# A change to a kernel

A Trainium2 kernel in Tile. Each change is traced through the code before it is run; then its result is given, and at the end why.

## The inputs

From the reference program:

~~~python
D_MODEL = 1024
BATCH = 1
SEQ = 512
DEPTH = 1
DEC_BATCH = 1
DEC_SEQ = 1024
PAST_LEN = 128
D_MIX = D_MODEL
D_ATTN = D_MIX // 2
D_POOL = D_MIX - D_ATTN
HEAD_DIM = 64
N_HEADS = D_ATTN // HEAD_DIM
N_KV_HEADS = 2
GROUP = N_HEADS // N_KV_HEADS
D_Q = N_HEADS * HEAD_DIM
D_KV = N_KV_HEADS * HEAD_DIM
POOL_WINDOWS = (2, 4, 8, 16)
N_POOL_GROUPS = len(POOL_WINDOWS)
POOL_GROUP_DIM = D_POOL // N_POOL_GROUPS
D_IN = D_Q + 2 * D_KV + D_POOL
D_FF = 4 * D_MODEL
GRID_W = 64
ROPE_THETA = 10000.0
Q_BLOCK = 128
EPS = 1e-6
N_MOD = 6
kernel_name = "hymba_attn_pool_encoder"
_first_inputs = setup_inputs
_drawn_inputs = setup_inputs
def setup_inputs(seed: int = 0) -> dict:
    key = jax.random.key(seed)
    ks = jax.random.split(key, 20)
    f32 = jnp.float32
    def nrm(k, shape, scale):
        return jax.random.normal(k, shape, f32) * scale
    def gain(k, shape):
        return 1.0 + 0.02 * jax.random.normal(k, shape, f32)
    return {
        "x_prompt": nrm(ks[0], (BATCH, SEQ, D_MODEL), 1.0),
        "x_sample": nrm(ks[1], (DEC_BATCH, DEC_SEQ, D_MODEL), 1.0),
        "c_prompt": nrm(ks[2], (BATCH, D_MODEL), 1.0),
        "c_sample": nrm(ks[3], (DEC_BATCH, D_MODEL), 1.0),
        "w_ada": nrm(ks[4], (DEPTH, D_MODEL, N_MOD * D_MODEL), 0.5 * D_MODEL ** -0.5),
        "b_ada": nrm(ks[5], (DEPTH, N_MOD * D_MODEL), 0.01),
        "g_pre_mix": gain(ks[6], (DEPTH, D_MODEL)),
        "g_post_mix": gain(ks[7], (DEPTH, D_MODEL)),
        "g_pre_mlp": gain(ks[8], (DEPTH, D_MODEL)),
        "g_post_mlp": gain(ks[9], (DEPTH, D_MODEL)),
        "w_in": nrm(ks[10], (DEPTH, D_MODEL, D_IN), D_MODEL ** -0.5),
        "g_q": gain(ks[11], (DEPTH, HEAD_DIM)),
        "g_k": gain(ks[12], (DEPTH, HEAD_DIM)),
        "w_pool": nrm(ks[13], (DEPTH, N_POOL_GROUPS, POOL_GROUP_DIM, POOL_GROUP_DIM), POOL_GROUP_DIM ** -0.5),
        "pool_scale": gain(ks[14], (DEPTH, D_POOL)),
        "w_out": nrm(ks[15], (DEPTH, D_MIX, D_MODEL), D_MIX ** -0.5),
        "w_ff1": nrm(ks[16], (DEPTH, D_MODEL, D_FF), D_MODEL ** -0.5),
        "w_ff2": nrm(ks[17], (DEPTH, D_FF, D_MODEL), D_FF ** -0.5),
    }
def setup_inputs(seed=0):
    import zlib
    import numpy as np
    out = dict(_first_inputs(seed))
    spreads = {}
    factors = {'b_ada': 3.901,
     'g_pre_mix': 8.0,
     'g_post_mix': 23.143,
     'g_pre_mlp': 98.729,
     'g_post_mlp': 105.773,
     'g_q': 118.64,
     'g_k': 121.396,
     'pool_scale': 68.161}
    for name, (base, spread) in spreads.items():
        noise = np.random.default_rng([zlib.crc32(name.encode()), seed]).standard_normal(out[name].shape)
        drawn = base * np.exp(spread * noise) if base else spread * noise
        out[name] = __import__('jax').numpy.asarray(drawn.astype(out[name].dtype))
    for name, factor in factors.items():
        out[name] = (out[name] * factor).astype(out[name].dtype)
    return out
def setup_inputs(seed=0):
    import zlib
    import numpy as np
    out = dict(_drawn_inputs(seed))
    spreads = {}
    factors = {'g_pre_mlp': 2.675, 'g_post_mlp': 2.771, 'g_q': 8.0, 'g_k': 8.0}
    for name, (base, spread) in spreads.items():
        noise = np.random.default_rng([zlib.crc32(name.encode()), seed]).standard_normal(out[name].shape)
        drawn = base * np.exp(spread * noise) if base else spread * noise
        out[name] = __import__('jax').numpy.asarray(drawn.astype(out[name].dtype))
    for name, factor in factors.items():
        out[name] = (out[name] * factor).astype(out[name].dtype)
    return out
~~~

## The kernel

This version passes the check below.

~~~python
from contextlib import ExitStack
import concourse.bass as bass
import concourse.tile as tile
from concourse import mybir
from concourse._compat import with_exitstack
F32 = mybir.dt.float32
F32R = mybir.dt.float32r
I32 = mybir.dt.int32
BF16 = mybir.dt.bfloat16
AF = mybir.ActivationFunctionType
AL = mybir.AluOpType
AX = mybir.AxisListType
PSUM = bass.MemoryType.PSUM
KB = 8
NFB = 32
EPS = 1e-6
MAGIC = float(0x5F3759DF)
V_GPM, V_GQM, V_GPL, V_GQL, V_PS, V_B, V_C = 0, 8, 16, 24, 32, 36, 84
NV = 100
def weave(fg, bgs):
    credit = [0.0] * len(bgs)
    for _ in fg:
        for i, (bg, rate) in enumerate(bgs):
            credit[i] += rate
            while credit[i] >= 1.0:
                credit[i] -= 1.0
                next(bg, None)
def drain(g):
    for _ in g:
        pass
def chain(*gs):
    for g in gs:
        yield from g
@with_exitstack
def hymba_encoder_layer(ctx, tc, xp, xs, ns_, vec, gqk, rope, edge, ident_in, w_ada_c,
                        w_in_k, w_in, w_pool, w_out, w_ff1, w_ff2, yp, ys):
    nc = tc.nc
    T = {0: 512, 1: 1024}
    NH = {0: 1, 1: 2}
    X = {0: xp, 1: xs}
    Y = {0: yp, 1: ys}
    def open_pool(name, bufs=1, **kw):
        g = tc.tile_pool(name=name, bufs=bufs, reuse_waits="tile", **kw)
        p = g.__enter__()
        return p, (lambda: g.__exit__(None, None, None))
    def open_each(prefix, n, **kw):
        ps = [open_pool(f"{prefix}{i}", **kw) for i in range(n)]
        def close():
            for _, c in reversed(ps):
                c()
        return [p for p, _ in ps], close
    const = ctx.enter_context(tc.tile_pool(name="const", bufs=1))
    rpool = ctx.enter_context(tc.tile_pool(name="rpool", bufs=2))
    st_p = ctx.enter_context(tc.tile_pool(name="stats", bufs=2))
    dram = ctx.enter_context(tc.tile_pool(name="dram", bufs=1, space=bass.MemoryType.DRAM))
    ps_mm = ctx.enter_context(tc.tile_pool(name="ps_mm", bufs=2, space=PSUM))
    ps_s = ctx.enter_context(tc.tile_pool(name="ps_s", bufs=1, space=PSUM))
    ps_t = ctx.enter_context(tc.tile_pool(name="ps_t", bufs=2, space=PSUM))
    ps_x = ctx.enter_context(tc.tile_pool(name="ps_x", bufs=1, space=PSUM))
    ps_m = ctx.enter_context(tc.tile_pool(name="ps_m", bufs=1, space=PSUM))
    q_d = {c: dram.tile([4, 64, 2, 2, T[c]], F32, name=f"q_d{c}") for c in (0, 1)}
    a_d = {c: dram.tile([4, 2, 2, 64, T[c]], F32, name=f"a_d{c}") for c in (0, 1)}
    p_d = {c: dram.tile([4, 128, T[c]], F32, name=f"p_d{c}") for c in (0, 1)}
    x1_d = {c: dram.tile([8, 128, T[c]], F32, name=f"x1_d{c}") for c in (0, 1)}
    dma = nc.sync.dma_start
    put = nc.scalar.dma_start
    vt = const.tile([128, NV], F32, name="vt")
    dma(vt, vec)
    ident = const.tile([128, 128], F32, name="ident")
    dma(ident, ident_in)
    ones = const.tile([128, 128], F32, name="ones")
    nc.vector.memset(ones, 1.0)
    mod = const.tile([128, 48, 2], F32, name="mod")
    a_mix = const.tile([128, KB, 2], F32, name="a_mix")
    a_mlp = const.tile([128, KB, 2], F32, name="a_mlp")
    gg_mix = const.tile([128, KB, 2], F32, name="gg_mix")
    gg_mlp = const.tile([128, KB, 2], F32, name="gg_mlp")
    edge_t = const.tile([128, 4, 2, 8], F32, name="edge_t")
    wp = const.tile([128, 4, 128], F32, name="wp")
    def bvec(off, n):
        return vt[:, off:off + n].unsqueeze(2).to_broadcast([128, n, 2])
    sc = const.tile([128, 2, KB], F32, name="sc")
    cvt = vt[:, V_C:V_C + 16].rearrange("p (c k) -> p c k", c=2)
    nc.scalar.activation(out=sc, in_=cvt, func=AF.Exp, scale=-1.0)
    nc.vector.tensor_scalar(sc, sc, 1.0, None, op0=AL.add)
    nc.vector.reciprocal(sc, sc)
    nc.vector.tensor_tensor(sc, sc, cvt, AL.mult)
    def load_raw(src, n=1024):
        r = rpool.tile([128, 1024], F32, tag="raw", name="raw")
        dma(r[:, :n], src)
        return r
    wp_ = [None]
    def load_w(src, n=1024, dst=None):
        r = load_raw(src, n)
        if dst is None:
            fh, fl = (wp_[0].tile([128, 1024], F32R, tag=t, name=t)[:, :n] for t in ("wh", "wl"))
        else:
            fh, fl = dst()
        nc.scalar.activation(out=fh, in_=r[:, :n], func=AF.Copy)
        nc.vector.tensor_tensor(fl, r[:, :n], fh.bitcast(F32), AL.subtract)
        return tuple(f.rearrange("p (k m) -> p k m", m=128) for f in (fh, fl))
    w_seq = []
    w_ready = []
    AHEAD = 2
    def next_w():
        while w_seq and len(w_ready) < AHEAD + 1:
            w_ready.append(load_w(*w_seq.pop(0)))
        return w_ready.pop(0)
    def mm_tile():
        return ps_mm.tile([128, 512], F32, tag="mm", name="mm")
    def block(ps, wh, wl, acts, ks=range(KB)):
        for i, k in enumerate(ks):
            ah, al = acts[k]
            nc.tensor.matmul(ps, lhsT=wh[:, k, :], rhs=ah, start=(i == 0), stop=False)
            nc.tensor.matmul(ps, lhsT=wh[:, k, :], rhs=al, start=False, stop=False)
            nc.tensor.matmul(ps, lhsT=wl[:, k, :], rhs=ah, start=False, stop=(i == len(ks) - 1))
            if i % 2 or i == len(ks) - 1:
                yield
    def rsqrt_small(out, ms, shape, pool, tag):
        t = pool.tile(shape, F32, tag=tag + "t", name="rs_t")
        nc.vector.tensor_scalar(out.bitcast(I32), ms.bitcast(I32), -0.5, MAGIC, op0=AL.mult, op1=AL.add)
        for _ in range(3):
            nc.vector.tensor_tensor(t, out, out, AL.mult)
            nc.vector.scalar_tensor_tensor(t, t, -0.5, ms, op0=AL.mult, op1=AL.mult)
            nc.vector.scalar_tensor_tensor(out, t, 1.5, out, op0=AL.add, op1=AL.mult)
    def norm_bc(ms, n=4):
        rs = st_p.tile([128, n], F32, tag="nv_rs", name="nv_rs")
        rsqrt_small(rs, ms, [128, n], st_p, "nv")
        r = ps_m.tile([128, n * 128], F32, tag="m", name="nv_r")
        for j in range(n):
            nc.tensor.matmul(r[:, j * 128:(j + 1) * 128], lhsT=rs[:, j:j + 1].to_broadcast([128, 128]),
                             rhs=ident, start=True, stop=True)
        rt = st_p.tile([128, n * 128], F32, tag="nv_R", name="nv_R")
        nc.scalar.activation(out=rt, in_=r, func=AF.Copy)
        return rt
    def square_sums(m, sq, first, last):
        n = m.shape[1]
        for j in range(n):
            nc.tensor.matmul(m[:, j, :], lhsT=sq[:, j * 128:(j + 1) * 128], rhs=ones[:, 0:m.shape[2]],
                             start=first and j == 0, stop=last and j == n - 1)
    def sums_tile(n=4):
        return ps_m.tile([128, n, 128], F32, tag="m", name="nv_m")
    def norm_sums(m):
        n = m.shape[1]
        ms = st_p.tile([128, n], F32, tag="nv_ms", name="nv_ms")
        nc.vector.tensor_scalar(ms, m[:, :, 0], 1.0 / 1024.0, EPS, op0=AL.mult, op1=AL.add)
        return norm_bc(ms, n)
    def norm_vec(sqs):
        m = sums_tile(sqs[0].shape[1] // 128)
        for i, sq in enumerate(sqs):
            square_sums(m, sq, i == 0, i == len(sqs) - 1)
        return norm_sums(m)
    def sumsq_add(ss, src, m, eng):
        sq = ss if m == 0 else st_p.tile([128, 512], F32, tag="sq", name="sq")[:, :src.shape[-1]]
        nc.scalar.activation(out=sq, in_=src, func=AF.Square)
        if 0 < m < KB - 1:
            eng.tensor_tensor(ss, ss, sq, AL.add)
        return sq
    def modulate(xt, R, a, sh, hh, hl):
        nc.vector.tensor_tensor(xt, xt, R, AL.mult)
        nc.scalar.activation(out=xt, in_=xt, func=AF.Identity, bias=sh, scale=a)
        nc.scalar.activation(out=hh, in_=xt, func=AF.Copy)
        nc.vector.tensor_tensor(hl, xt, hh.bitcast(F32), AL.subtract)
    def gemv_part(c, jb, r, cb, out):
        return nc.vector.tensor_tensor_reduce(out=out, in0=r, in1=cb, op0=AL.mult, op1=AL.add,
                                              scale=1.0, scalar=0.0, accum_out=mod[:, jb, c:c + 1])
    def mod_mix(c, k):
        mc = mod[:, k:k + 9:8, c]
        nc.vector.tensor_tensor(mc, mc, vt[:, V_B + k:V_B + k + 9:8], AL.add)
        nc.vector.scalar_tensor_tensor(a_mix[:, k, c:c + 1], mod[:, 8 + k, c:c + 1], 1.0,
                                       vt[:, V_GPM + k:V_GPM + k + 1], op0=AL.add, op1=AL.mult)
    def gemv_cols(c, cb, lo=16, hi=48, pool=None):
        for jb in range(lo, hi):
            if pool is None:
                r = load_raw(w_ada_c[jb])
            else:
                r = pool.tile([128, 1024], F32, tag="g", name="g", bufs=1)
                dma(r, w_ada_c[jb])
            ins = gemv_part(c, jb, r, cb, r)
            if pool is not None:
                tc.keep_in_program_order(ins)
            if jb % 8 == 7:
                j0 = jb - 7
                mc = mod[:, j0:j0 + 8, c]
                nc.vector.tensor_tensor(mc, mc, vt[:, V_B + j0:V_B + j0 + 8], AL.add)
                if j0 == 16:
                    nc.vector.tensor_tensor(gg_mix[:, :, c], mc, vt[:, V_GQM:V_GQM + 8], AL.mult)
                if j0 == 32:
                    nc.vector.scalar_tensor_tensor(a_mlp[:, :, c], mc, 1.0, vt[:, V_GPL:V_GPL + 8],
                                                   op0=AL.add, op1=AL.mult)
                if j0 == 40:
                    nc.vector.tensor_tensor(gg_mlp[:, :, c], mc, vt[:, V_GQL:V_GQL + 8], AL.mult)
            yield
    def make_cb(c, cb):
        for hf in range(2):
            m = ps_m.tile([128, 512], F32, tag="m", name="cbm")
            for k in range(4):
                kb = hf * 4 + k
                nc.tensor.matmul(m[:, k * 128:(k + 1) * 128],
                                 lhsT=sc[:, c, kb:kb + 1].to_broadcast([128, 128]), rhs=ident,
                                 start=True, stop=True)
            nc.scalar.activation(out=cb[:, hf * 512:(hf + 1) * 512], in_=m, func=AF.Copy)
    attc, attc_close = open_pool("attc", side="right")
    inp, inp_close = open_pool("inp", side="right")
    attp, attp_close = open_pool("attp", side="right")
    pq, pq_close = open_pool("pq", side="right")
    pa, pa_close = open_pool("pa")
    pb, pb_close = open_pool("pb")
    pc, pc_close = open_each("pc", 3)
    pd, pd_close = open_pool("pd")
    ac = {0: attp, 1: attc}
    vst = {c: ac[c].tile([128, T[c] // 128, 2, 2, 64], F32R, name=f"vst{c}") for c in (1, 0)}
    kst = {c: ac[c].tile([128, 2, T[c]], F32, name=f"kst{c}") for c in (1, 0)}
    cb0 = inp.tile([128, 1024], F32, name="cb0")
    tabs = inp.tile([128, 4, 8, 64], F32, name="tabs")
    def tmp(name, tag):
        return inp.tile([128, 512], F32, tag=tag, name=name, bufs=1 if tag == "ub" else 2)
    def setup_rest():
        dma(edge_t, edge)
        dma(wp.rearrange("p g d -> p (g d)"), w_pool)
        gt = tmp("gt", "y")
        dma(gt[:, 0:128], gqk.partition_broadcast(128))
        nc.vector.tensor_scalar(gt[:, 0:64], gt[:, 0:64], 0.125, None, op0=AL.mult)
        cst = tmp("cs", "t2")
        dma(cst, rope)
        cs = cst.rearrange("p (a b d) -> p a b d", a=2, b=8)
        def gb(lo):
            return gt[:, lo:lo + 32].unsqueeze(1).to_broadcast([128, 8, 32])
        for qk in range(2):
            o = 64 * qk
            nc.gpsimd.tensor_tensor(tabs[:, 2 * qk, :, 0:32], cs[:, 0], gb(o), AL.mult)
            nc.gpsimd.tensor_tensor(tabs[:, 2 * qk, :, 32:64], cs[:, 0], gb(o + 32), AL.mult)
            nc.gpsimd.tensor_scalar(tabs[:, 2 * qk + 1, :, 0:32], cs[:, 1], -1.0, None, op0=AL.mult)
            nc.gpsimd.tensor_tensor(tabs[:, 2 * qk + 1, :, 0:32], tabs[:, 2 * qk + 1, :, 0:32], gb(o + 32), AL.mult)
            nc.gpsimd.tensor_tensor(tabs[:, 2 * qk + 1, :, 32:64], cs[:, 1], gb(o), AL.mult)
    R_t = {}
    h_t = {}
    n_post = [0]
    s2 = ps_s.tile([128, 1024], F32, tag="s", name="s2")
    def pre_norm(hf):
        ms = st_p.tile([128, 4], F32, tag="pn_ms", name="pn_ms")
        for j in range(4):
            x = raw_tile()
            dma(x, ns_[hf * 4 + j])
            nc.scalar.activation(out=x, in_=x, func=AF.Square, accum_out=ms[:, j:j + 1])
            yield
        nc.vector.tensor_scalar(ms, ms, 1.0 / 1024.0, EPS, op0=AL.mult, op1=AL.add)
        R_t[1, hf] = norm_bc(ms)
        yield
    def raw_tile():
        return rpool.tile([128, 1024], F32, tag="raw", name="raw")
    def make_h(c, hf, pool):
        R = R_t[c, hf]
        for k in range(KB):
            hh = pool[k].tile([128, 512], F32R, name=f"hh{hf}_{k}")
            hl = pool[k].tile([128, 512], F32R, name=f"hl{hf}_{k}")
            if k % 2 == 0:
                x2 = raw_tile().rearrange("p (k t) -> p k t", k=2)
                dma(x2, X[c][k:k + 2, :, hf * 512:(hf + 1) * 512].rearrange("k p t -> p k t"))
            modulate(x2[:, k % 2], R, a_mix[:, k, c:c + 1], mod[:, k, c:c + 1], hh, hl)
            h_t[c, hf, k] = (hh, hl)
            yield
    def evac(ps, t=None):
        t = st_p.tile([128, 512], F32, tag="ss", name="xT") if t is None else t
        nc.scalar.activation(out=t, in_=ps, func=AF.Copy)
        return t
    def natural(xT, pool=None, tag="t", out=None):
        t = (pool or ps_t).tile([128, 512], F32, tag=tag, name="nat") if out is None else out
        for j in range(4):
            nc.tensor.transpose(t[:, j * 128:(j + 1) * 128], xT[:, j * 128:(j + 1) * 128], ident)
        return t
    def qk_post(c, hf, xT, blk):
        is_q = blk < 4
        n_post[0] += 1
        t = natural(xT, ps_m, "m") if n_post[0] % 2 else natural(xT, out=s2[:, 512:1024])
        yield
        sq = st_p.tile([128, 512], F32, tag="sq", name="sqh")
        nc.scalar.activation(out=sq, in_=t, func=AF.Square)
        ms = st_p.tile([128, 8], F32, tag="qms", name="qms")
        nc.vector.tensor_reduce(ms, sq.rearrange("p (g d) -> p g d", d=64), AX.X, AL.add)
        nc.vector.tensor_scalar(ms, ms, 1.0 / 64.0, EPS, op0=AL.mult, op1=AL.add)
        rs = st_p.tile([128, 8], F32, tag="qrs", name="qrs")
        rsqrt_small(rs, ms, [128, 8], st_p, "q")
        yield
        y = tmp("y", "y")
        nc.vector.tensor_tensor(y.rearrange("p (g d) -> p g d", d=64), t.rearrange("p (g d) -> p g d", d=64),
                                rs.unsqueeze(2).to_broadcast([128, 8, 64]), AL.mult)
        b0 = hf * 4
        tC = tabs[:, 0 if is_q else 2, b0:b0 + 4, :].unsqueeze(2).to_broadcast([128, 4, 2, 64])
        tS = tabs[:, 1 if is_q else 3, b0:b0 + 4, :].unsqueeze(2).to_broadcast([128, 4, 2, 64])
        t2 = tmp("t2", "t2")
        y4, b4 = (z.rearrange("p (j h d) -> p j h d", j=4, h=2) for z in (y, t2))
        nc.vector.tensor_tensor(b4[:, :, :, 0:32], y4[:, :, :, 32:64], tS[:, :, :, 0:32], AL.mult)
        nc.vector.tensor_tensor(b4[:, :, :, 32:64], y4[:, :, :, 0:32], tS[:, :, :, 32:64], AL.mult)
        nc.vector.tensor_tensor(y4, y4, tC, AL.mult)
        nc.vector.tensor_tensor(y, y, t2, AL.add)
        yield
        tt = natural(y)
        hl = inp.tile([128, 2, 512], F32R, tag="rh", name="rh", bufs=2)
        nc.scalar.activation(out=hl[:, 0], in_=tt, func=AF.Copy)
        nc.vector.tensor_tensor(hl[:, 1], tt, hl[:, 0].bitcast(F32), AL.subtract)
        sl = slice(hf * 512, (hf + 1) * 512)
        if is_q:
            for h in range(2):
                put(q_d[c][blk, :, h, :, sl], hl[h * 64:h * 64 + 64].bitcast(F32))
        else:
            for p in range(2):
                for h in range(2):
                    put(kst[c][p * 64:p * 64 + 64, h, sl], hl[h * 64:h * 64 + 64, p].bitcast(F32))
        yield
    def v_post(c, hf, xT):
        t = natural(xT)
        tv = t.rearrange("p (j h d) -> p j h d", j=4, h=2)
        vh = vst[c][:, hf * 4:hf * 4 + 4, :, 0, :]
        vl = vst[c][:, hf * 4:hf * 4 + 4, :, 1, :]
        nc.scalar.activation(out=vh, in_=tv, func=AF.Copy)
        nc.vector.tensor_tensor(vl, tv, vh.bitcast(F32), AL.subtract)
        yield
    u_t = {}
    def u_evac(c, hf, ps, g):
        n = T[c]
        if hf == 0:
            u = pq.tile([128, 8 + 512 + 8], F32, name=f"up{g}") if c == 0 else \
                inp.tile([128, 8 + 1024 + 8], F32, tag="u", name="u", bufs=1)
            nc.gpsimd.memset(u[:, 0:8], 0.0)
            nc.gpsimd.memset(u[:, 8 + n:16 + n], 0.0)
            u_t[c, g] = u
        nc.scalar.activation(out=u_t[c, g][:, 8 + hf * 512:8 + (hf + 1) * 512], in_=ps, func=AF.Copy)
    def u_post(c, g):
        u = u_t[c, g]
        w = 2 << g
        hw = w // 2
        for f in range(NH[c]):
            t0 = f * 512
            cur, off, width, step = u, 8 + t0 - hw, 512 + w - 1, 1
            for lv in range(g + 1):
                width -= step
                nx = inp.tile([128, 528], F32, tag=f"pl{lv % 2}", name="pl", bufs=1)
                (nc.gpsimd if c and lv == 0 else nc.vector).tensor_tensor(nx[:, :width], cur[:, off:off + width],
                                                              cur[:, off + step:off + step + width], AL.add)
                cur, off = nx, 0
                step *= 2
                yield
            mx = tmp("mx", "ub")
            uc = u[:, 8 + t0:8 + t0 + 512]
            nc.vector.scalar_tensor_tensor(mx, cur[:, :512], 1.0 / w, uc, op0=AL.mult, op1=AL.subtract)
            if f == 0:
                nc.vector.tensor_tensor(mx[:, 0:hw], cur[:, 0:hw], edge_t[:, g, 0, 0:hw], AL.mult)
                nc.vector.tensor_tensor(mx[:, 0:hw], mx[:, 0:hw], uc[:, 0:hw], AL.subtract)
            if f == NH[c] - 1 and hw > 1:
                e0 = 512 - (hw - 1)
                nc.vector.tensor_tensor(mx[:, e0:512], cur[:, e0:512], edge_t[:, g, 1, 0:hw - 1], AL.mult)
                nc.vector.tensor_tensor(mx[:, e0:512], mx[:, e0:512], uc[:, e0:512], AL.subtract)
            for _ in range(1 + 2 * c):
                yield
            pp = ps_t.tile([128, 512], F32, tag="t", name="pp")
            nc.tensor.matmul(pp, lhsT=wp[:, g, :], rhs=mx, start=True, stop=True)
            po = st_p.tile([128, 512], F32, tag="sq", name="po")
            nc.scalar.activation(out=po, in_=pp, func=AF.Copy, scale=vt[:, V_PS + g:V_PS + g + 1])
            put(p_d[c][g, :, t0:t0 + 512], po)
            yield
    STRIPES = (4, 5, 0, 1, 2, 3, 6, 7, 8, 9)
    def in_proj_p():
        pss = [mm_tile() for _ in range(2)]
        pss += [ps_t.tile([128, 512], F32, tag="t", name="tb") for _ in range(2)]
        pss += [s2[:, 0:512], s2[:, 512:1024], ps_x.tile([128, 512], F32, tag="x", name="xb")]
        hp = []
        ss = st_p.tile([128, 512], F32, tag="ss", name="ss")
        for k in range(KB):
            t = pd.tile([128, 512], F32, name=f"hp{k}")
            dma(t, xp[k])
            hp.append(t)
        for k in range(KB):
            if k == 0:
                nc.scalar.activation(out=ss, in_=hp[k], func=AF.Square)
            else:
                sq = st_p.tile([128, 512], F32, tag="sq", name="sq")
                nc.scalar.activation(out=sq, in_=hp[k], func=AF.Square)
                nc.vector.tensor_tensor(ss, ss, sq, AL.add)
        R = norm_vec([ss])
        make_cb(0, cb0)
        make_cb(1, cb1)
        for k in range(KB):
            g = []
            for jb in (k, 8 + k):
                r = pa.tile([128, 1024], F32, tag="ga", name="ga", bufs=5)
                dma(r, w_ada_c[jb])
                junk = inp.tile([128, 1024], BF16, tag="u", name="junk", bufs=1)
                gemv_part(0, jb, r, cb0, junk)
                g.append((jb, r))
            w = pb.tile([128, 7, 128], F32, name=f"pw{k}")
            dma(w.rearrange("p b m -> p (b m)"), w_in_k[k])
            mod_mix(0, k)
            nc.vector.tensor_tensor(hp[k], hp[k], R, AL.mult)
            nc.scalar.activation(out=hp[k], in_=hp[k], func=AF.Identity, bias=mod[:, k, 0:1], scale=a_mix[:, k, 0:1])
            for i in range(7):
                nc.tensor.matmul(pss[i], lhsT=w[:, i, :], rhs=hp[k], start=(k == 0), stop=(k == KB - 1))
                yield
            for jb, r in g:
                gemv_part(1, jb, r, cb1, r)
            mod_mix(1, k)
        xs_ = {}
        for i in (2, 3, 0, 4, 5, 1):
            xs_[STRIPES[i]] = evac(pss[i], pq.tile([128, 512], F32, name=f"xp{i}"))
        u_evac(0, 0, pss[6], 0)
        yield
        posts.append(qk_post(0, 0, xs_[4], 4))
        posts.append(qk_post(0, 0, xs_[0], 0))
        posts.append(v_post(0, 0, xs_[5]))
        posts.append(u_post(0, 0))
        rp = run_posts()
        for g in range(1, 4):
            w = pc[g - 1].tile([128, 8, 128], F32, name=f"pu{g}")
            dma(w, w_in[6 + g].rearrange("p k m -> p (k m)"))
            ps = mm_tile()
            for k in range(KB):
                nc.tensor.matmul(ps, lhsT=w[:, k, :], rhs=hp[k], start=(k == 0), stop=(k == KB - 1))
                if k % 2:
                    next(rp, None)
                yield
            u_evac(0, 0, ps, g)
            posts.append(u_post(0, g))
        for b in (1, 2, 3):
            posts.append(qk_post(0, 0, xs_[b], b))
        for _ in rp:
            yield
    S_IN = (4, 5, 9, 0, 8, 1, 7, 2, 6, 3)
    def in_proj_s():
        pend, pend_u = [], []
        ws = {}
        for blk, hf in [(b, f) for f in range(2) for b in S_IN[:3]] + [(b, f) for b in S_IN[3:] for f in range(2)]:
            if hf == 0:
                ws[blk] = next_w()
            wh, wl = ws[blk]
            ps = mm_tile()
            for _ in block(ps, wh, wl, [h_t[1, hf, k] for k in range(KB)]):
                for q in (pend, pend_u, pend_u):
                    if q and next(q[0], 1) == 1:
                        q.pop(0)
                yield
            if blk < 5:
                pend.append(qk_post(1, hf, evac(ps), blk))
            elif blk == 5:
                pend.append(v_post(1, hf, evac(ps)))
            else:
                while pend_u and hf == 0:
                    drain(pend_u.pop(0))
                u_evac(1, hf, ps, blk - 6)
                if hf == 1:
                    pend_u.append(u_post(1, blk - 6))
        while pend or pend_u:
            for q in (pend, pend_u):
                if q and next(q[0], 1) == 1:
                    q.pop(0)
            yield
    def attention(c, pool):
        n = T[c]
        nkb = n // 128
        ns = n // 512
        units = [(qb, j) for j in range(4) for qb in range(nkb)]
        state = {}
        def qk(u, h):
            qb, j = units[u]
            kv = j // 2
            if h == 0:
                qc = 1
                if qb % qc == 0:
                    q2 = pool.tile([128, 2, 2, qc * 128], F32, tag="q", name="q", bufs=2)
                    for dup in range(2):
                        dma(q2[dup * 64:dup * 64 + 64],
                                            q_d[c][j, :, :, :, qb * 128:(qb + qc) * 128])
                    state["q"] = q2
                q = state["q"][:, :, :, qb % qc * 128:qb % qc * 128 + 128].bitcast(F32R)
                ph = pool.tile([128, nkb, 2, 128], F32R, tag="ph", name="ph", bufs=2)
                pl = pool.tile([128, nkb, 2, 128], F32R, tag="pl", name="pl", bufs=2)
                state[u] = {"q": q, "ph": ph, "pl": pl}
            q = state[u]["q"]
            s = ps_s.tile([128, 1024], F32, tag="s", name="s") if c else s2
            for f in range(ns):
                for p in range(2):
                    nc.tensor.matmul(s[:, f * 512:(f + 1) * 512], lhsT=q[:, h, p, :],
                                     rhs=kst[c][:, kv, f * 512:(f + 1) * 512].bitcast(F32R),
                                     start=(p == 0), stop=(p == 1))
            mx = st_p.tile([128, 1], F32, tag="amx", name="amx", bufs=3)
            den = st_p.tile([128, 1], F32, tag="aden", name="aden", bufs=3)
            nc.vector.tensor_reduce(mx, s[:, :n], AX.X, AL.max, negate=True)
            pr = pool.tile([128, n], F32, tag="p", name="p", bufs=3)
            nc.scalar.activation(out=pr, in_=s[:, :n], func=AF.Exp, bias=mx, accum_out=den)
            nc.vector.reciprocal(den, den)
            if h == 0:
                nc.scalar.activation(out=pr, in_=pr, func=AF.Copy, scale=den)
            else:
                nc.vector.tensor_scalar(pr, pr, den, None, op0=AL.mult)
            state[u][h] = pr
        def tr(u, h, f):
            pr = state[u][h]
            t = ps_t.tile([128, 4, 128], F32, tag="t", name="pT")
            for k in range(4):
                nc.tensor.transpose(t[:, k, :], pr[:, (4 * f + k) * 128:(4 * f + k + 1) * 128], ident)
            hi = state[u]["ph"][:, 4 * f:4 * f + 4, h, :]
            lo = state[u]["pl"][:, 4 * f:4 * f + 4, h, :]
            nc.scalar.activation(out=hi, in_=t, func=AF.Copy)
            nc.vector.tensor_tensor(lo, t, hi.bitcast(F32), AL.subtract)
        def pv(u):
            qb, j = units[u]
            kv = j // 2
            st = state.pop(u)
            x = ps_x.tile([128, 2, 128], F32, tag="x", name="x")
            for k in range(nkb):
                v = vst[c][:, k, kv].rearrange("p a d -> p (a d)")
                nc.tensor.matmul(x, lhsT=v, rhs=st["ph"][:, k], start=(k == 0), stop=False)
                nc.tensor.matmul(x, lhsT=v, rhs=st["pl"][:, k], start=False, stop=(k == nkb - 1))
                if k % 4 == 3:
                    yield
            ao = pool.tile([128, 2, 128], F32, tag="ao", name="ao", bufs=2)
            nc.scalar.activation(out=ao, in_=x, func=AF.Copy)
            put(a_d[c][j].rearrange("h p d t -> (p d) h t")[:, :, qb * 128:(qb + 1) * 128], ao)
        nu = len(units)
        for i in range(2 * nu + 3):
            if i < 2 * nu:
                qk(i // 2, i % 2)
                yield
            if 1 <= i <= 2 * nu:
                for f in range(ns):
                    tr((i - 1) // 2, (i - 1) % 2, f)
                    yield
            if i >= 3 and i % 2 == 1:
                yield from pv((i - 3) // 2)
    ss_t = {}
    acc = {}
    hb = {}
    ring = [[], 0]
    land_ = [None, 0]
    def land():
        return land_[0].tile([128, 512], F32, tag="x", name="x", bufs=land_[1])
    def pair():
        pools, n = ring
        ring[1] += 1
        n %= sum(b for _, b in pools)
        for i, (pool, b) in enumerate(pools):
            if n < b:
                return tuple(pool.tile([128, 512], F32R, tag=f"f{t}{i}", name=f"f{t}", bufs=b) for t in "hl")
            n -= b
    def hi_lo(c, hf):
        return [(t[:, 0], t[:, 1]) for t in hb[c, hf]]
    def out_proj(c, hf):
        sl = slice(hf * 512, (hf + 1) * 512)
        acts = {}
        for k in (4, 5, 6, 7, 0, 1, 2, 3):
            if k < 4:
                if k < 2:
                    r, r2 = acc[c, hf][2 * k:2 * k + 2]
                else:
                    t = raw_tile()
                    r, r2 = t[:, 0:512], t[:, 512:1024]
                for p, z in enumerate((r, r2)):
                    for h in range(2):
                        dma(z[h * 64:h * 64 + 64], a_d[c][k, h, p, :, sl])
                nc.gpsimd.tensor_tensor(r, r, r2, AL.add)
            else:
                r = acc[c, hf][k]
                dma(r, p_d[c][k - 4, :, sl])
            hh, hl = pair()
            nc.scalar.activation(out=hh, in_=r, func=AF.Copy)
            nc.vector.tensor_tensor(hl, r, hh.bitcast(F32), AL.subtract)
            acts[k] = (hh, hl)
        yield
        ss = st_p.tile([128, 512], F32, tag="ss", name="ss")
        for m in range(KB):
            wh, wl = next_w()
            ps = mm_tile()
            yield from block(ps, wh, wl, acts, ks=(4, 5, 6, 7, 0, 1, 2, 3))
            nc.scalar.activation(out=acc[c, hf][m], in_=ps, func=AF.Copy)
            sq = sumsq_add(ss, acc[c, hf][m], m, nc.gpsimd)
        ss_t[c, hf] = ss, sq
    def out_post(c, hf):
        sl = slice(hf * 512, (hf + 1) * 512)
        R = norm_vec(ss_t[c, hf])
        yield
        sqs = []
        if c == 0:
            sums = sums_tile()
        else:
            ss = st_p.tile([128, 512], F32, tag="ss", name="ss2")
        for m in range(KB):
            mx = acc[c, hf][m]
            xt = land()
            dma(xt, X[c][m, :, sl])
            nc.vector.scalar_tensor_tensor(mx, mx, gg_mix[:, m, c:c + 1], R, op0=AL.mult, op1=AL.mult)
            (nc.gpsimd if m % 2 and c == 0 else nc.vector).tensor_tensor(mx, mx, xt, AL.add)
            put(x1_d[c][m, :, sl], mx)
            if c == 0:
                nc.scalar.activation(out=xt, in_=mx, func=AF.Square)
                sqs.append(xt)
                if m > 1:
                    square_sums(sums, sqs[m - 2], m == 2, False)
            else:
                sq = sumsq_add(ss, mx, m, nc.gpsimd)
            yield
        if c == 0:
            for m in (KB - 2, KB - 1):
                square_sums(sums, sqs[m], False, m == KB - 1)
            R2 = norm_sums(sums)
        else:
            R2 = norm_vec([ss, sq])
        yield
        for m, (hh, hl) in enumerate(hi_lo(c, hf)):
            modulate(acc[c, hf][m], R2, a_mlp[:, m, c:c + 1], mod[:, 24 + m, c:c + 1], hh, hl)
            yield
    def ffn_ops(c, groups, split):
        allh = [(hf, 0, 512) for hf in range(NH[c])]
        ops = []
        g0 = done = 0
        def ff1(fb, hfs):
            ops.append(((w_ff1[fb],), fb, None, hfs))
        for gi, G in enumerate(groups):
            first, last = gi == 0, gi == len(groups) - 1
            if first and split:
                for h in allh:
                    for fb in range(G):
                        ff1(fb, [h])
                done = G
            while done < min(g0 + G + 1, NFB):
                ff1(done, allh)
                done += 1
            if last and split:
                for h in allh[:-1] + [(NH[c] - 1, 0, 256), (NH[c] - 1, 256, 256)]:
                    for m in range(KB):
                        w = None
                        if h[0] == 0:
                            w = (w_ff2[m, :, g0:g0 + G, :], G * 128) + \
                                ((lambda m=m: tuple(hb[c, 0][m][:, i, :G * 128] for i in range(2)),) if m > 2 else ())
                        ops.append((w, None, (m, g0, G, first, last), [h]))
            else:
                for m in range(KB):
                    ops.append(((w_ff2[m, :, g0:g0 + G, :], G * 128), None, (m, g0, G, first, last), allh))
            g0 += G
        return ops
    def ffn(c, pool, ops, fin, last_group):
        f_t = {}
        kept = {}
        for w, fb, cols, hfs in ops:
            if w is None:
                wh, wl = kept[cols[0]]
            else:
                wh, wl = next_w()
            for hf, t0, n in hfs:
                ps = mm_tile()[:, :n]
                if fb is not None:
                    yield from block(ps, wh, wl, hi_lo(c, hf))
                    r = land() if c == 0 else pool.tile([128, 512], F32, tag="r", name="r", bufs=2)
                    fh, fl = pair()
                    nc.scalar.activation(out=r, in_=ps, func=AF.Relu)
                    nc.scalar.activation(out=fh, in_=r, func=AF.Square)
                    nc.gpsimd.tensor_tensor(r, r, r, AL.mult)
                    nc.vector.tensor_tensor(fl, r, fh.bitcast(F32), AL.subtract)
                    f_t[fb, hf] = (fh, fl)
                    continue
                m, g0, G, first, last = cols
                if last and (m, hf) == (0, 0):
                    last_group()
                sl = slice(t0, t0 + n)
                a = acc[c, hf][m][:, sl]
                yield from block(ps, wh, wl, [tuple(f[:, sl] for f in f_t[g0 + i, hf]) for i in range(G)], range(G))
                if first:
                    nc.scalar.activation(out=a, in_=ps, func=AF.Copy)
                else:
                    nc.vector.tensor_tensor(a, a, ps, AL.add)
                if last:
                    kept[m] = wh, wl
                    if m == 0 and t0 == 0:
                        ss_t[c, hf] = st_p.tile([128, 512], F32, tag="ss", name="ssf")
                    ss = ss_t[c, hf][:, sl]
                    sq = sumsq_add(ss, a, m, nc.vector)
                    if m == KB - 1:
                        fin((c, hf, [ss, sq], t0, n))
    def finish(c, hf, sqs, t0=0, n=512, lands=4):
        sl = slice(hf * 512 + t0, hf * 512 + t0 + n)
        g = 512 // n
        steps = range(0, KB, g)
        xts = {}
        def load(m):
            xts[m] = land()
            dma(xts[m].rearrange("p (m t) -> p m t", m=g), x1_d[c][m:m + g, :, sl].rearrange("m p t -> p m t"))
        for m in steps[:lands]:
            load(m)
        R = norm_vec(sqs)
        yield
        for m in steps:
            if m not in xts:
                load(m)
            for i in range(g):
                a = acc[c, hf][m + i][:, t0:t0 + n]
                xt = xts[m][:, i * n:i * n + n]
                out = a if g == 1 else xt
                gg = gg_mlp[:, m + i, c:c + 1]
                if (m + i) % (2 if g == 1 else 3) == 1:
                    nc.scalar.activation(out=a, in_=a, func=AF.Copy, scale=gg)
                    nc.gpsimd.tensor_tensor(a, a, R, AL.mult)
                    nc.gpsimd.tensor_tensor(out, a, xt, AL.add)
                else:
                    nc.vector.scalar_tensor_tensor(a, a, gg, R, op0=AL.mult, op1=AL.mult)
                    nc.vector.tensor_tensor(out, a, xt, AL.add)
                yield
                yield
            dma(Y[c][m:m + g, :, sl].rearrange("m p t -> p m t"),
                (a if g == 1 else xts[m]).rearrange("p (m t) -> p m t", m=g))
    posts = []
    def run_posts():
        while posts:
            for _ in posts.pop(0):
                yield
    cb1 = pa.tile([128, 1024], F32, name="cb1")
    ip = in_proj_p()
    for _ in range(20):
        next(ip)
    setup_rest()
    weave(ip, [(chain(pre_norm(0), pre_norm(1)), 0.32)])
    for z in (pd_close, pc_close, pb_close, pa_close):
        z()
    pq_close()
    wpool = ctx.enter_context(tc.tile_pool(name="wpool", bufs=3, reuse_waits="tile"))
    wp_[0] = wpool
    hs0, hs0_close = open_each("hs0", KB)
    hs1, hs1_close = open_each("hs1", KB)
    drain(make_h(1, 0, hs0))
    w_seq += [(w_in[b],) for b in S_IN]
    w_seq += [(w_out[m],) for m in range(KB)]
    p_ops = ffn_ops(0, [7, 7, 6, 6, 6], False)
    w_seq += [op[0] for op in p_ops]
    w_seq += [(w_out[m],) for _ in range(2) for m in range(KB)]
    s_ops = ffn_ops(1, [5, 5, 5, 5, 4, 4, 4], True)
    w_seq += [op[0] for op in s_ops if op[0]]
    for _ in range(3):
        w_ready.append(load_w(*w_seq.pop(0)))
    drain(make_h(1, 1, hs1))
    att0, att0_close = open_pool("att0", side="right")
    bg = attention(0, att0)
    gv = gemv_cols(0, cb0, 16, 40, inp)
    gv = chain([0] * 6, gv)
    bg = chain([0] * 6, bg)
    weave(in_proj_s(), [(bg, 1.2), (gv, 0.3)])
    drain(bg)
    drain(gv)
    att0_close()
    attp_close()
    inp_close()
    hs1_close()
    hs0_close()
    def hb_tiles(pools, name):
        return [p.tile([128, 2, 512], F32R, name=f"{name}{i}") for i, p in enumerate(pools)]
    def acc_tiles(pools, name):
        return [p.tile([128, 512], F32, name=f"{name}{i}") for i, p in enumerate(pools)]
    ea, ea_close = open_each("ea", KB)
    eb, eb_close = open_each("eb", KB)
    hb[0, 0] = hb[1, 1] = hb_tiles(ea, "hA")
    acc[0, 0] = acc[1, 1] = acc_tiles(eb, "accA")
    f0, f0_close = open_pool("f0")
    ring[:] = [(f0, 8)], 0
    land_[:] = f0, 4
    att1, att1_close = open_pool("att1", side="right")
    bg = attention(1, att1)
    cb = f0.tile([128, 1024], F32, name="cb")
    weave(out_proj(0, 0), [(bg, 0.5)])
    def gemv_rest():
        make_cb(0, cb)
        yield from gemv_cols(0, cb, 40)
        make_cb(1, cb)
        yield from gemv_cols(1, cb)
    gv = gemv_rest()
    fin = []
    weave(out_post(0, 0), [(bg, 1.5)])
    weave(ffn(0, f0, p_ops, fin.append, lambda: None), [(bg, 1.0), (gv, 0.2)])
    drain(bg)
    drain(gv)
    att1_close()
    attc_close()
    f0_close()
    fa, fa_close = open_pool("fa", side="right")
    ed, ed_close = open_each("ed", KB, side="right")
    fb, fb_close = open_pool("fb", side="right")
    ec, ec_close = open_each("ec", KB)
    f1, f1_close = open_pool("f1")
    hb[1, 0] = hb_tiles(ec, "hB")
    acc[1, 0] = acc_tiles(ed, "accB")
    ring[:] = [(fa, 8), (fb, 4)], 0
    land_[:] = f1, 4
    weave(out_proj(1, 0), [(finish(*fin.pop()), 0.7)])
    weave(out_proj(1, 1), [(out_post(1, 0), 0.7)])
    op = out_post(1, 1)
    fin = []
    right = [fb_close]
    def last_group():
        right.pop()()
        fx, fx_close = open_pool("fx", side="right")
        right.append(fx_close)
        land_[:] = fx, 8
    def finished(a):
        fin.append(finish(*a, lands=8))
    for _ in chain(ffn(1, f1, s_ops, finished, last_group), [0]):
        next(op, None)
        if fin and next(fin[0], 1) == 1:
            fin.pop(0)
    drain(op)
    for f in fin:
        drain(f)
    for z in (f1_close, ec_close, right[0], ed_close, fa_close, eb_close, ea_close):
        z()
_ORDER = ["xp", "xs", "ns_", "vec", "gqk", "rope", "edge", "ident", "w_ada_c", "w_in_k", "w_in", "w_pool",
          "w_out", "w_ff1", "w_ff2"]
def _layout(i):
    import numpy as np
    def a(name):
        return np.asarray(i[name])
    def cols(v):
        return v.reshape(-1, 128).T
    def xt(v):
        return v[0].T.reshape(8, 128, -1)
    def stat(w):
        k, m = w.shape
        return w.reshape(k // 128, 128, m // 128, 128).transpose(2, 1, 0, 3)
    w_ada = a("w_ada")[0]
    w_in = a("w_in")[0]
    rows = (np.arange(1024) // 64).astype(np.float32)
    colp = (np.arange(1024) % 64).astype(np.float32)
    inv = (np.float32(1.0) / (np.float32(10000.0) ** (np.arange(16, dtype=np.float32) / np.float32(16)))).astype(np.float32)
    ang = np.concatenate([rows[:, None] * inv, colp[:, None] * inv], axis=1).astype(np.float32)
    rope = np.stack([np.cos(ang), np.sin(ang)]).astype(np.float32).reshape(2, 8, 128, 32).transpose(2, 0, 1, 3)
    edge = np.ones((128, 4, 2, 8), np.float32)
    for g in range(4):
        hw = 1 << g
        for t in range(hw):
            edge[:, g, 0, t] = np.float32(1.0) / np.float32(t + hw)
        for t in range(hw - 1):
            edge[:, g, 1, t] = np.float32(1.0) / np.float32(2 * hw - 1 - t)
    out = {
        "xp": xt(a("x_prompt")), "xs": xt(a("x_sample")),
        "ns_": a("x_sample")[0].reshape(8, 128, 1024),
        "vec": np.concatenate([cols(a(n)[0]) for n in ("g_pre_mix", "g_post_mix", "g_pre_mlp", "g_post_mlp",
                                                       "pool_scale", "b_ada", )]
                              + [cols(a("c_prompt")[0]), cols(a("c_sample")[0])], axis=1),
        "gqk": np.concatenate([a("g_q")[0], a("g_k")[0]]).reshape(1, 128)[0],
        "rope": rope.reshape(128, 512), "edge": edge, "ident": np.eye(128, dtype=np.float32),
        "w_ada_c": w_ada.T.reshape(48, 128, 1024),
        "w_in_k": w_in[:, np.concatenate([np.arange(128) + 128 * b for b in (4, 5, 0, 1, 2, 3, 6)])]
        .reshape(8, 128, 896),
        "w_in": stat(w_in), "w_pool": a("w_pool")[0].transpose(1, 0, 2).reshape(128, 512),
        "w_out": stat(a("w_out")[0]), "w_ff1": stat(a("w_ff1")[0]), "w_ff2": stat(a("w_ff2")[0]),
    }
    return {k: np.ascontiguousarray(v) for k, v in out.items()}
def kernel(**inputs):
    import numpy as np
    import concourse.bacc as bacc
    from concourse.bass_utils import run_bass_kernel_spmd
    arrs = _layout(inputs)
    nc = bacc.Bacc("TRN2", target_bir_lowering=False, num_devices=1)
    feed, args = {}, []
    for n in _ORDER:
        feed[f"in_{n}"] = arrs[n]
        args.append(nc.dram_tensor(f"in_{n}", arrs[n].shape, mybir.dt.from_np(arrs[n].dtype), kind="ExternalInput").ap())
    for n, t in (("yp", 512), ("ys", 1024)):
        args.append(nc.dram_tensor(f"out_{n}", (8, 128, t), F32, kind="ExternalOutput").ap())
    with tile.TileContext(nc) as tc:
        hymba_encoder_layer(tc, *args)
    r = run_bass_kernel_spmd(nc, [feed], core_ids=[0])
    res = r.results[0]
    return tuple(np.ascontiguousarray(res[f"out_{n}"].reshape(1024, t).T[None])
                 for n, t in (("yp", 512), ("ys", 1024)))
~~~

## The check

Each version is built for the chip and then run in the instruction-level simulator with its race detector on. The run must end, and the outputs must be finite and agree with the reference within bounds. A version can fail by a data race, a semaphore race, a deadlock, NaN or inf, wrong values, a read of memory that it has not written, or a refusal by the build. The simulator fills memory that was never written with NaN and refuses most reads of bytes that still belong to an earlier tile. Tile gives a tile its slot at its first write; tiles of one tag take their slots in the order in which the code first writes them, while other ready work may be reordered; a deadlock over slots is found when the kernel is built.

## Change 1, to the kernel above

~~~diff
--- before.py
+++ after.py
@@ -737,9 +737,7 @@
     att0, att0_close = open_pool("att0", side="right")
     bg = attention(0, att0)
     gv = gemv_cols(0, cb0, 16, 40, inp)
-    gv = chain([0] * 6, gv)
-    bg = chain([0] * 6, bg)
-    weave(in_proj_s(), [(bg, 1.2), (gv, 0.3)])
+    weave(in_proj_s(), [(chain([0] * 6, bg), 1.2), (chain([0] * 6, gv), 0.3)])
     drain(bg)
     drain(gv)
     att0_close()
~~~

### Trace

1. The diff has one hunk. The rebinding lines `gv = chain([0] * 6, gv)` and `bg = chain([0] * 6, bg)` go, and the two `chain` objects are built inside the `weave` argument list. `bg` and `gv` keep naming the raw generators `attention(0, att0)` and `gemv_cols(0, cb0, 16, 40, inp)`. Tiles reached: att0 tags q, ph, pl, p, ao; `inp` tag g; `mod`, `gg_mix`, `a_mlp`; DRAM `a_d[0]`. No shape, bank or tag is edited.

2. Instruction order inside `weave`: the wrappers are the same, with the same rates 1.2 and 0.3, so the interleaving while `weave` runs is the old one. The difference can only lie after it, in `drain(bg)` and `drain(gv)`.

3. Question: what state do the raw generators have after `weave` returns? `chain` runs `yield from g`. The two chain objects are now held only by the argument list and by `weave`'s locals. When `weave` returns their last reference goes, and Python closes a suspended generator on destruction. Closing one suspended in `yield from g` also closes `g`. So a chain that is not exhausted closes its raw generator, and the later `drain` gets nothing. In the old code the names held the chains, so they survived. It matters only for a generator that is unfinished.

4. Length of `in_proj_s`: 20 (blk, hf) pairs, and `block` over 8 ks yields at i = 1, 3, 5, 7, giving 80 yields. The tail depends on the posts. A `qk_post` takes 5 nexts (4 yields and the end), a `v_post` 2, and `pend` gets one next per yield, 4 per block. Backlog of `pend` after each of the blocks 1 to 20: 5, 3, 0, 5, 3, 0, 5, 6, 2, 0, 5, 6, 2, 0, 5, 6, 2, 0, 5, 6.

5. `pend_u` gets 8 nexts per block. `u_post(1, g)` takes 2(g + 5) + 1 nexts: 17 for g = 3 added at block 6, gone in block 9; 15 at block 10, gone in block 12; 13 at block 14, gone in block 16; 11 at block 18, gone in block 20. The tail is therefore the 6 nexts of `pend`, 6 yields. The foreground has 86 yields in all.

6. Attention: 16 units and `range(35)`. Yields are 32 from `qk`, 32 from `tr` (ns = 1), and 16 from `pv` (only k = 3), so 80, plus 6 dummies, plus one next to run the last `ao` and `put`: 87 nexts. At 1.2 that is reached at about yield 73 of 86. The attention chain is exhausted inside `weave`; closing it loses nothing.

7. gemv: `range(16, 40)` is 24 columns, plus 6 dummies, so the work needs 30 nexts. At 0.3 over 86 yields only 25 are given (25.8 credit). Of these 6 are dummies and 19 are columns: jb 16 to 34. The generator stands at the yield after jb = 34 when the chain dies, and is closed. `drain(gv)` then emits nothing, so jb 35 to 39 are never issued.

8. What is lost: `mod[:, 35:40, 0]`, and at jb = 39 with j0 = 32 the bias add and `scalar_tensor_tensor(a_mlp[:, :, c], mc, 1.0, ...)` for c = 0. The j0 = 16 and 24 groups were finished, so `gg_mix` and the shift rows 24 to 31 are good.

9. Could another line write `a_mlp[:, :, 0]`? `gemv_rest` calls `gemv_cols(0, cb, 40)`, which begins at 40, and `gemv_cols(1, cb)`, which writes column c = 1. No line writes column 0.

10. Reader: `out_post(0, 0)` calls `modulate(acc[c, hf][m], R2, a_mlp[:, m, c:c + 1], ...)` with c = 0; the activation takes that as `scale`. It comes before the weave with `gv`, so in the code's order nothing has written any of `a_mlp` by then. The ScalarE scale pointer reads unwritten bytes.

11. Other places: the `inp` tag g tile has finished users before `inp_close`, and nothing waits for the missing columns, so no hang follows.

12. Forecast: the first fault, certain on every schedule, is the read of never-written `a_mlp[:, 0, 0:1]`. NaN in `yp` would be the consequence if that read were let through, so the unwritten read ranks first.

Verdict before the run: it reads memory that it has not written, or goes out of bounds (chance of passing: 4 in 100).

### Result

The version read memory that it had not written, or went out of bounds.

~~~text
RuntimeError: Attempt to read data for sbuf tensor a_mlp_97 (id: 11) accessed memory that's uninitialized
~~~

## Trying a fix

Steps 3, 7 and 8 found this fault. The `a_mlp_97` of the message is `a_mlp`, whose column 0 lost its only writer when the temporary chain closed `gv` after jb = 34. The repair can let the raw generator outlive its wrapper; doing so in `chain` keeps the inline wrappers.

~~~diff
--- before.py
+++ after.py
@@ -31,5 +31,6 @@
 def chain(*gs):
     for g in gs:
-        yield from g
+        for step in g:
+            yield step
 @with_exitstack
 def hymba_encoder_layer(ctx, tc, xp, xs, ns_, vec, gqk, rope, edge, ident_in, w_ada_c,
~~~

A `for` loop does not close its iterator when the wrapper is closed, and the name `gv` still holds the raw generator. `drain(gv)` should resume after jb = 34 and issue jb 35 to 39, including the `a_mlp` write. The other `chain` users ignore yielded values and send nothing in, so their order stays. Tile requests and instructions should match the passing kernel, with no new slot or space total; the small risk is an unseen dependence on generator lifetime. Chance of passing: 97 in 100.

The patched version passed the check.

The run confirms that the patched version passes; it was not run on a chip. The patch cures the fault: `drain(gv)` picks up the raw generator and issues jb 35 to 39. It gives up nothing of the change and adds no order, though `chain` no longer closes a generator that is still named elsewhere. Restoring `gv = chain([0] * 6, gv)` before `weave`, and passing `gv` itself to `weave`, is another place to mend.

## Why change 1 failed

The deciding rule is Python's: closing a generator suspended in `yield from` also closes the one it delegates to, while a `for` loop leaves that one open as long as something else refers to it. Before the change the rebound names `gv` and `bg` kept the chains alive past `weave`, so the drains finished the work. A chip would be harmed too (not run), since column 0 is never computed and stale bytes would scale the prompt's MLP input.

The trace in hindsight. The forecast of the trace was right. Step 3 decided it, with steps 7 to 10 following it to the reader. Recounting gives the same totals as steps 4 to 7. The result settles that the unwritten read is met before any NaN in an output. Step 12's remark that NaN in `yp` would follow if the read were let through was not run. The patched version keeps both inline wrappers and passes, which bears out that their placement does harm only through the closing.

To carry over. When a change moves a wrapper generator from a name into a call's argument, count whether it is exhausted inside that call; if not, and it is left suspended in a `yield from`, its destruction closes the generator it delegates to, and a later drain of that generator emits nothing.
